# A change to a kernel

A Trainium2 kernel in raw Bass. Each change is traced through the code before it is run; then its result is given, and at the end why.

## The inputs

From the reference program:

~~~python
D_MODEL = 2048
BATCH = 1
SEQ = 256
DEPTH = 1
BLOCK = 128
N_BRANCH = 4
BRANCH_W = D_MODEL // 4
A_HEADS = 4
A_HD = BRANCH_W // (2 * A_HEADS)
B_WIDTH = BRANCH_W
B_BLOCKS = 8
B_CONV = 4
B_C = 8.0
C_HEADS = 4
C_HD = BRANCH_W // C_HEADS
D_HEADS = 8
D_KV = 2
D_GROUP = D_HEADS // D_KV
D_HD = BRANCH_W // D_HEADS
WINDOW = 128
D_FF = -(-8 * D_MODEL // (3 * 256)) * 256
IN_SIZES = (
    2 * A_HEADS * A_HD, 2 * A_HEADS * A_HD, 2 * A_HEADS * A_HD,
    B_WIDTH, B_WIDTH,
    C_HEADS * C_HD, C_HEADS * C_HD, C_HEADS * C_HD, C_HEADS,
    D_HEADS * D_HD, D_KV * D_HD, D_KV * D_HD,
    N_BRANCH * D_MODEL,
)
IN_COLS = sum(IN_SIZES)
RMS_EPS = 1e-6
NEG_INF = -1e30
HEAD_DIM = 128
N_MEM = 256
GRID_W = 64
DIL_PAIRS = ((128, 1), (512, 4), (2048, 16))
A_HEADS_PER_GROUP = 2
A_HEADS_2 = A_HEADS_PER_GROUP * len(DIL_PAIRS)
A_BLOCK = 64
B_Q_HEADS = 6
B_KV_HEADS = 2
B_QBLOCK = 128
ROPE_THETA = 10000.0
N_BRANCH_2 = 3
REL_BUCKETS = 32
REL_MAX_DIST = 1024
def setup_inputs(seed=0):
    out = dict(first_inputs(seed))
    for name, value in second_inputs(seed + 1).items():
        if name != "x":
            out[name + "_2"] = value
    return out
def setup_inputs(seed=0):
    import zlib
    import numpy as np
    out = dict(_drawn_inputs(seed))
    spreads = {}
    factors = {'b_gate': 8.0,
     'diff_lk1': 3.684,
     'diff_lq2': 3.863,
     'diff_subln': 5.655,
     'lru_ba': 8.0,
     'lru_bx': 8.0,
     'swa_sinks': 8.0,
     'norm_ffn': 3.802,
     'g_mix_2': 5.373,
     'g_qa_2': 8.0,
     'g_ka_2': 8.0,
     'g_qb_2': 8.0,
     'g_kb_2': 8.0,
     'g_mem_2': 8.0,
     'g_qc_2': 8.0,
     'g_kc_2': 8.0,
     'g_ffn_2': 8.0}
    for name, (base, spread) in spreads.items():
        noise = np.random.default_rng([zlib.crc32(name.encode()), seed]).standard_normal(out[name].shape)
        drawn = base * np.exp(spread * noise) if base else spread * noise
        out[name] = jnp.asarray(drawn.astype(out[name].dtype))
    for name, factor in factors.items():
        out[name] = (out[name] * factor).astype(out[name].dtype)
    return out
~~~

## The kernel

This version passes the check below. Parts that the changes do not touch are left out, as marked.

~~~python
import math
from contextlib import ExitStack
import numpy as np
import concourse.bass as bass
from concourse import mybir
F32 = mybir.dt.float32
F32R = mybir.dt.float32r
BF16 = mybir.dt.bfloat16
ALU = mybir.AluOpType
ACT = mybir.ActivationFunctionType
AX = mybir.AxisListType.X
P = 128
SEQ = 256
D = 2048
KT = D // P
BW = 512
NB = D // BW
D_FF = 5632
FF_PARTS = (6, 5)
CHUNK_KT = 4
HALF_KT = 2
RAW_SLOTS, PART_SLOTS = 3, 4
AHEAD = 3
# ... lines 24 to 26 left out
KB = 1024
SPANS = ((0, P), (P, 3 * P))
class Block:
    def __init__(self, label, name, b, k0, kn, cols, left, frees=1):
        self.label, self.name, self.b, self.k0, self.kn, self.cols = label, name, b, k0, kn, cols
        self.left, self.frees = left, frees
def stream_plan():
    full = lambda label, name, b, left, **kw: Block(label, name, b, 0, KT, BW, left, **kw)
    plan = [full(f"keep{b}", "w_in", b, "u") for b in range(5)]
# ... lines 36 to 42 left out
    def ffn(mark, gate, up, down, left):
        blocks, block = [], 0
# ... lines 45 to 54 left out
    for n, (y, tiles) in enumerate((("y_cross", 4), ("y_gqa", 6), ("y_dil", 2))):
# ... lines 56 to 63 left out
        self.blocks = stream_plan()
        self.at = {b.label: i for i, b in enumerate(self.blocks)}
        self.chunks, self.halves, self.last_half = [], [], []
# ... lines 67 to 81 left out
class Lanes:
    def __init__(self):
        self.movers, self.tasks, self.made, self.took = [], [], {}, []
    def step(self):
        for lane in (self.movers, self.tasks):
            while lane:
                piece = lane[0]
                if piece[2] > 0:
                    piece[2] -= 1
                    piece[3] += 1
                    break
                try:
                    piece[2] = (next(piece[1]) or 1) - 1
                    piece[3] += 1
                    break
                except StopIteration:
                    lane.remove(piece)
                    self.took.append((piece[0], piece[3]))
    def active(self, name):
        return any(piece[0] == name for lane in (self.movers, self.tasks) for piece in lane)
    def finish(self, name):
        while self.active(name):
            self.step()
    def mover(self, name, part):
        self.movers.append([name, part, 0, 0])
    def task(self, name, part):
        self.tasks.append([name, part, 0, 0])
# ... lines 109 to 113 left out
    def until(self, left, k):
        while self.made.get((left, k), 0) < parts_of(left):
            assert self.movers or self.tasks, (left, k)
            self.step()
# ... lines 118 to 150 left out
ROTATE = Steps("lo_a", "lo_b", "lo", "hi_a", "hi_b", "hi")
HEAD_RUNS = {"kc": [("kc", 0, 0, 4)], "qc": [("qc", 0, 0, 4)], "qb": [("qb", 0, 0, 4)],
             "kb": [("qb", 4, 0, 2), ("kb", 0, 2, 4)], "a0": [("qa", 0, 0, 4)],
# ... lines 154 to 159 stand in the diff
    return 2 if left == "y_dil" else 1
def turn_steps(j, left):
    return 2 if j == NB - 1 and left in ("m", "m2", "v", "v2") else 4
def walk(plan, lanes, stream, evacuate, part):
    def mover(name, *args):
        lanes.mover(name, part(name.split(":")[0], *args))
    def task(name, *args):
        lanes.task(name, part(name.split(":")[0], *args))
# ... lines 168 to 186 left out
    def residual(blocks, kind, left=None, gain=None):
# ... lines 188 to 194 left out
    def ffn(mark, left, gain):
        block = 0
        for half, n in enumerate(FF_PARTS):
            for j in range(n):
                gate, up = plan[f"{mark}gate{block + j}"], plan[f"{mark}up{block + j}"]
                stream(gate)
                if j:
                    lanes.finish(f"hidden_move:{mark}{half}{j - 1}")
                evacuate("ffn_gate", gate, mark, block + j)
                stream(up)
                evacuate("ffn_up", up, gate, mark, block + j)
                mover(f"hidden_move:{mark}{half}{j}", up, f"{mark}hidden{half}", j, block + j)
            last = half == len(FF_PARTS) - 1
# ... lines 208 to 217 stand in the diff
            stream(plan["keep_misc"])
# ... lines 219 to 226 stand in the diff
            task("lru")
        if b == 5:
            task("win")
    task("fox")
    mixing("", 4, ("lru", "diff", "win", "fox"))
    residual([f"out{j}" for j in range(NB)], "out", "v", 1)
    soon("ffn_rows:f1", "f1", at=1)
    task("memory")
# ... lines 235 to 260 left out
class Memory:
    def __init__(self, nc, ctx):
        self.nc = nc
        self.at = (nc.sbuf_base + 31) // 32 * 32
        x, raw = self.region(16 * KB), self.region(RAW_SLOTS * 8 * KB)
        hi, lo = self.region(PART_SLOTS * 4 * KB), self.region(PART_SLOTS * 4 * KB)
        u, r, q = self.region(32 * KB), self.region(48 * KB), self.region(48 * KB)
        spot = self.spot
        self.resid = spot("resid", x, 0, [2, D])
        self.raw = spot("raw", raw, 0, [RAW_SLOTS, CHUNK_KT * BW])
        self.w_hi = spot("w_hi", hi, 0, [PART_SLOTS, HALF_KT * BW], F32R)
        self.w_lo = spot("w_lo", lo, 0, [PART_SLOTS, HALF_KT * BW], F32R)
        self.ident, self.diag_mask = self.small("ident", [P]), self.small("diag_mask", [P])
# ... lines 274 to 284 left out
        self.left = {}
        for name, base, kb, tiles in (("u", u, 0, KT), ("v", u, 0, KT), ("u2", u, 0, KT), ("v2", u, 0, KT),
                                      ("m", r, 0, KT), ("m2", r, 0, KT), ("f1hidden0", r, 0, 24),
                                      ("f1hidden1", r, 0, 24), ("f2hidden0", r, 0, 24), ("f2hidden1", r, 0, 24),
                                      ("mem", q, 8, KT), ("y_lru", q, 24, 4), ("y_diff", q, 32, 4),
                                      ("y_win", q, 40, 4), ("y_fox", r, 40, 4), ("y_cross", q, 36, 4),
                                      ("y_gqa", q, 24, 6), ("y_dil", q, 44, 2)):
# ... lines 292 to 301 left out
        self.keep = (self.lxT, self.lgT, self.aqT, self.akT, self.av, self.dqT, self.cqT, self.ckT, self.cv)
# ... lines 303 to 311 left out
        self.work, self.work2, self.xc = (spot("lru_work", q, 16, [4, SEQ]), spot("lru_work2", q, 20, [4, SEQ]),
                                          spot("xc", q, 24, [4, SEQ]))
        self.gate = [spot(f"gate{i}", q, 4 * i, [2, BW]) for i in range(2)]
        self.mixed = spot("mixed", q, 8, [2, D])
# ... lines 316 to 322 stand in the diff
        self.dest = {"qa": spot("qaT", r, 0, [6, SEQ]), "ka": spot("kaT", r, 6, [6, SEQ]),
                     "qb": spot("qbT", r, 18, [6, SEQ]), "kb": spot("kbT", r, 24, [2, SEQ]),
                     "qc": spot("qcT", r, 28, [4, SEQ]), "kc": spot("kcT", r, 32, [4, SEQ])}
# ... lines 326 to 357 left out
    def spot(self, name, base, kb, shape, dtype=F32):
        return self.nc.alloc_sbuf_tensor_at(name, [P, *shape], dtype, offset=base + int(kb * KB))
# ... lines 360 to 366 left out
    def stage_of(self, heads):
        return self.stage_m if heads == "kc" else self.stage[(HEADS.index(heads) + 1) % 2]
# ... lines 369 to 377 stand in the diff
    "x_squares", "q_scales", "keep_turned",
    "lru_dve", "lru_pe", "lru_act", "lam_landed", "diff_pe", "diff_dve", "diff_act", "diff_squares", "diff_root",
    "win_pe", "win_dve", "win_act", "fox_pe", "fox_dve", "fox_act", "sums_stored", "sums_landed",
    "bias_landed0", "bias_landed1", "gate_tanh", "mixed_added", "ffn_tanh", "ffn_scales", "v_squares", "u2_squares", "v2_squares",
    "mem_landed", "mem_squares", "gain12_done", "q_gain_done",
    "onehots_landed", "bias_rows_summed", "bias_rows_copied", "bias_rows_stored", "bias_spread",
# ... lines 384 to 390 stand in the diff
def columns_of(view, j):
    return view[:, j * BW:(j + 1) * BW]
def sync_program(e, m, s, plan, dram, out):
    def load_chunk(c):
        name, b, k, n, cols = plan.chunks[c]
        if c >= RAW_SLOTS:
            e.wait_ge(s["w_lo_done"], plan.last_half[c - RAW_SLOTS] + 1)
# ... lines 398 to 414 stand in the diff
        e.wait_ge(s["token0_done"], j + 1)
        e.dma_start(columns_of(out[0], j), columns_of(m.resid[:, 0, :], j)).then_inc(s["tokens_stored"], 16)
        e.wait_ge(s[f"acc_freed{b.slot}"], b.after)
        e.dma_start(columns_of(out[1], j), columns_of(m.resid[:, 1, :], j)).then_inc(s["tokens_stored"], 16)
    e.wait_ge(s["tokens_stored"], 16 * 2 * NB)
def pool_program(e, m, s, dram):
    scaled = [0]
    def inverse_root(o, squares, n, done):
        scaled[0] += 1
        e.tensor_scalar(o, squares, 1.0 / n, EPS, ALU.mult, ALU.add).then_inc(s["pool_scaled"], 1)
        e.wait_ge(s["pool_scaled"], scaled[0])
# ... lines 426 to 433 left out
    e.memset(m.ones[:, :], 1.0).then_inc(s["filled"], 1)
    e.memset(m.minus_half[:, :], -0.5).then_inc(s["filled"], 1)
    e.wait_ge(s["filled"], 2)
# ... lines 437 to 442 stand in the diff
                     ("table", m.table[0:32, :]),
                     ("lru_gate_w", m.gate_w[:, :, :])):
        e.dma_start(to, dram[name]).then_inc(s["consts_landed"], 16)
    e.dma_start(m.sink_rows[:, :], dram["sinks"].partition_broadcast(P)).then_inc(s["consts_landed"], 16)
    e.dma_start(m.lam_vec[:, :, :].rearrange("p a b -> p (a b)"), dram["lam_vectors"].partition_broadcast(P)).then_inc(
# ... lines 448 to 453 left out
    e.dma_start(dram["scratch_sums"], m.cfT[0:4, :]).then_inc(s["sums_stored"], 16)
    e.wait_ge(s["sums_stored"], 16)
    e.dma_start(m.sums_all[:, :, :].rearrange("p a b -> p (a b)"),
                dram["scratch_sums"].rearrange("a b -> (a b)").unsqueeze(0).partition_broadcast(P)).then_inc(
        s["sums_landed"], 16)
    row_root(1, m.row_scale["f1"][0])
    for j in range(NB):
        if j:
            e.wait_ge(s["mem_lo"], CHUNK_KT * j)
            e.wait_ge(s["mem_squares"], 2 * j)
        e.dma_start(m.memT[:, :, :], dram["memT"][:, CHUNK_KT * j:CHUNK_KT * (j + 1), :]).then_inc(s["mem_landed"], 16)
        for t in range(2):
            e.dma_start(m.mem_in[:, t, :], columns_of(dram["mem"][t], j)).then_inc(s["mem_landed"], 16)
    row_root(2, m.r_mem)
    def final_row(j):
        e.dma_start(m.final_row[j % 2][:, :],
                    dram["norm_final"][0:1, j * BW:(j + 1) * BW].partition_broadcast(P)).then_inc(
            s[f"final_row_landed{j % 2}"], 16)
    e.wait_ge(s["mem_lo"], KT)
    e.dma_start(m.onehots[0:33, :, :], dram["c_onehots"].rearrange("g p c -> p g c")).then_inc(s["onehots_landed"], 16)
    for g in range(3):
        e.wait_ge(s["bias_rows_copied"], g + 1)
        e.dma_start(dram["scratch_rows"][2 * g:2 * g + 2, :], m.bias_rows[0:2, :]).then_inc(s["bias_rows_stored"], 16)
        e.wait_ge(s["bias_rows_stored"], 16 * (g + 1))
        for h in (2 * g, 2 * g + 1):
            e.dma_start(dram["scratch_bias"][h], dram["scratch_rows"][h:h + 1, :].partition_broadcast(P)).then_inc(
# ... lines 480 to 484 left out
    e.dma_start(m.rope[:, :, :, :], dram["c_rope"]).then_inc(s["rope_landed"], 16)
    e.dma_start(m.head_gain_rows[:, :, :].rearrange("p a b -> p (a b)"),
                dram["head_gain_rows"].partition_broadcast(P)).then_inc(s["rope_landed"], 16)
# ... lines 488 to 496 left out
    for i in range(4):
        hh, qt = divmod(i, 2)
        if i >= 2:
            e.wait_ge(s["dil_pe"], DIL_PE("turn1", i - 2))
        for g in range(3):
            rows = dram["scratch_bias"][2 * g + hh]
# ... lines 503 to 505 left out
def tensor_program(e, m, s, plan):
    lanes = Lanes()
    ready, seen = {}, {}
    bank_free = [None] * 4
    turn = {"task": 0, "moved": 0}
    head_ready = {}
    def need(pair):
        sem, value = pair
        if seen.get(sem, 0) < value:
            seen[sem] = value
            e.wait_ge(s[sem], value)
    def freed(b):
        return (f"acc_freed{b.slot}", b.after)
    def task_bank():
        i = 2 + turn["task"] % 2
        turn["task"] += 1
        if bank_free[i]:
            need(bank_free[i])
        return i, m.bank[i]
    def matmul(o, w, x, start=True, stop=True):
        return e.matmul(o, w, x, start=start, stop=stop, skip_group_check=True)
    def transposes(o, tiles, done):
        need(("ident_landed", 16))
# ... lines 529 to 534 stand in the diff
        v = m.acc[b.slot]
# ... lines 536 to 547 stand in the diff
                for t in range(2):
                    o = v[:, t, 0:b.cols]
                    mm = matmul(o, tile(lhi, t), whi, first, last)
                    mm = matmul(o, tile(lhi, t), wlo, False, last)
                    mm = matmul(o, tile(llo, t), whi, False, last)
            mm.then_inc(s["half_read"], 1)
            lanes.step()
    def evacuate(kind, b, *more):
        pass
    def moved(left, j):
        yield turn_steps(j, left)
        turn["moved"] += 1
        tiles = range(4 * j, 4 * j + 4)
        lanes.wrote(left, tiles)
# ... lines 562 to 578 stand in the diff
        yield 1 + 4 + 3 + 16 + 1
        for n in range(4):
            i, bank = task_bank()
            need(("consts_landed", 16 * 10))
            need(("lru_dve", LRU_DVE("conv33")))
# ... lines 584 to 593 left out
    def paired_scores(o, q, k, done):
        for qt, (a, b) in enumerate(SPANS):
            for n in range(2):
                rows = slice(64 * n, 64 * n + 64)
                mm = matmul(o[n][:, a:b], q[rows, qt * P:(qt + 1) * P], k[rows, 0:b - a], qt == 0)
        mm.then_inc(s[done], 1)
    def banded_scores(o, q, k, done):
        for qt, (a, b) in enumerate(SPANS):
            mm = matmul(o[:, a:b], q[:, qt * P:(qt + 1) * P], k[:, 0:b - a], qt == 0)
        mm.then_inc(s[done], 1)
# ... lines 604 to 607 left out
    def diff():
# ... lines 609 to 636 left out
    def win():
# ... lines 638 to 642 left out
        for j in range(4):
# ... lines 644 to 658 left out
            for kv in range(2):
                rows = slice(64 * kv, 64 * kv + 64)
                mm = banded_av(bank[rows, :], m.dv, m.probT[kv], rows)
# ... lines 662 to 665 left out
    def fox():
# ... lines 667 to 693 left out
    def gate_tanh(b, q):
# ... lines 695 to 729 left out
        yield 12 if name in ("qb", "kb") else 7
        for kind, _, _, _ in HEAD_RUNS[name]:
            head_ready[kind] = ("heads_done", HEADS.index(name) + 1)
    def dense(name, n_heads, group, norms):
# ... lines 734 to 739 left out
        for h in range(n_heads):
# ... lines 741 to 745 left out
            for qt in range(2):
                mm = matmul(bank[:, qt * SEQ:(qt + 1) * SEQ], m.dest[kind][:, h, qt * P:(qt + 1) * P],
                            m.dest[keys][:, kv, :], qt == 0)
            mm.then_inc(s[f"{name}_pe"], 1)
# ... lines 750 to 766 left out
    def dil():
# ... lines 768 to 770 left out
        for n in range(4):
            hh, qt = divmod(n, 2)
            for g in range(3):
# ... lines 774 to 776 left out
                matmul(bank[:, 0:SEQ], m.dest["qa"][:, 2 * g + hh, qt * P:(qt + 1) * P],
                       m.dest["ka"][:, 2 * g + hh, :]).then_inc(s["dil_pe"], 1)
# ... lines 779 to 785 left out
                transposes(bank, [tile(flat, 3 * half + a) for a in range(3)], "dil_pe")
# ... lines 787 to 790 left out
            need(freed(plan["in2_3"]))
            need(freed(plan["in2_4"]))
            for a in range(6):
                g, st = divmod(a, 2)
                mm = matmul(bank[:, 0:P], m.va[:, st, (2 * g + hh) * P:(2 * g + hh + 1) * P],
                            m.probdT[n % 2][:, g, st, :], a == 0, a == 5)
            mm.then_inc(s["dil_pe"], 1)
            yield
# ... lines 799 to 805 stand in the diff
    walk(plan, lanes, stream, evacuate, lambda name, *args: work[name](*args))
    return lanes.took
def scalar_program(e, m, s, plan, dram):
    lanes = Lanes()
    turn = {"moved": 0, "split": 0, "junk": None, "head_squares": 0}
    def activate(o, a, func, **kw):
        return e.activation(o, a, func, **kw)
    def scaled(o, a, scale):
        return e.activation(o, a, ACT.Copy, scale=scale)
    def square_sum(a, o, done, value):
        if turn["junk"]:
            e.wait_ge(s[turn["junk"][0]], turn["junk"][1])
# ... lines 818 to 829 stand in the diff
            e.activation(m.w_hi[:, n % PART_SLOTS, 0:HALF_KT * cols],
                         m.raw[:, c % RAW_SLOTS, o * cols:(o + HALF_KT) * cols], ACT.Copy).then_inc(s["w_hi_done"], 1)
            turn["split"] += 1
    def bias_in(b, q):
        assert not lanes.active("lru")
# ... lines 835 to 853 left out
    def evacuate(kind, b, *more):
        v = m.acc[b.slot]
        freed = s[f"acc_freed{b.slot}"]
        if kind == "keep":
            n = more[0]
            to, scale = m.keep[n], {2: m.r_q64, 5: m.r_q64, 6: m.r_q128}.get(n, m.r_mix)
            e.wait_ge(s["half_read"], b.done)
# ... lines 861 to 869 left out
            scaled(to[:, 1, :], v[:, 1, :], scale[:, 1:2]).then_inc(freed, 1)
        elif kind == "keep_misc":
            e.wait_ge(s["half_read"], b.done)
            e.wait_ge(s["filled"], 4)
# ... lines 874 to 879 left out
        elif kind == "scaled_gate":
            q = more[0]
            e.wait_ge(s["half_read"], b.done)
# ... lines 883 to 892 left out
        elif kind == "ffn_gate":
            mark, i = more
            half_r = m.row_scale[mark][1]
            e.wait_ge(s["half_read"], b.done)
            if i == 0:
                e.wait_ge(s["ffn_scales"], 2 if mark == "f1" else 4)
            e.wait_ge(s["moved_lo"], turn["moved"])
# ... lines 900 to 902 left out
        elif kind == "heads":
            name = more[0]
            row_scale = m.r_mem if name == "mem0" else m.r12
            e.wait_ge(s["half_read"], b.done)
# ... lines 907 to 914 left out
        elif kind == "values":
# ... lines 916 to 919 left out
            e.wait_ge(s["half_read"], b.done)
# ... lines 921 to 924 left out
    def moved(left, j, turned, gain=None):
        yield turn_steps(j, left)
        turn["moved"] += 1
        hi = m.left[left][0]
        e.wait_ge(s["moved_turned"], turn["moved"])
        if gain is None:
            i = activate(hi[:, 4 * j:4 * j + 4, :], turned[:, :, :], ACT.Copy)
        else:
            for k in range(4 * j, 4 * j + 4):
                i = scaled(hi[:, k, :], turned[:, k - 4 * j, :], m.gain(gain, k))
        i.then_inc(s["moved_hi"], 1)
        lanes.wrote(left, range(4 * j, 4 * j + 4))
        yield
# ... lines 938 to 967 stand in the diff
        yield 1 + 4 + 3 + 16 + 1
        for n in range(4):
# ... lines 970 to 980 left out
        activate(m.work[:, :, :], m.decay[:, :, :], ACT.Exp).then_inc(s["lru_act"], 1)
# ... lines 982 to 988 left out
        activate(m.work[:, :, :], m.work[:, :, :], ACT.Sqrt).then_inc(s["lru_act"], 1)
# ... lines 990 to 994 left out
        activate(m.left["y_lru"][0][:, :, :], m.work[:, :, :], ACT.Copy).then_inc(s["lru_act"], 1)
# ... lines 996 to 1005 left out
    def diff():
        for h in range(4):
# ... lines 1008 to 1021 left out
            scaled(m.y_tok[h % 2][:, :, :], bank[:, 0:SEQ].rearrange("p (a b) -> p a b", a=2), 1.0).then_inc(
# ... lines 1023 to 1026 left out
            scaled(m.left["y_diff"][0][:, h, :], bank[:, 0:SEQ], m.diff_cols[:, 0:1]).then_inc(s["diff_act"], 1)
            lanes.wrote("y_diff", [h])
            yield
    def win():
# ... lines 1031 to 1055 left out
    def fox():
# ... lines 1057 to 1077 left out
    def gate_tanh(b, q):
# ... lines 1079 to 1131 left out
    def heads(name, b):
# ... lines 1133 to 1138 left out
        if name == "kc":
            e.wait_ge(s["q_gain_done"], 1)
            e.wait_ge(s["consts_landed"], 16 * 10)
# ... lines 1142 to 1150 left out
    def dense(name, n_heads, group, norms):
# ... lines 1152 to 1154 left out
        for h in range(n_heads):
# ... lines 1156 to 1171 left out
            e.wait_ge(s[f"{name}_pe"], DENSE_PE("turn", h))
            scaled(pT[:, :, :], bank[:, :].rearrange("p (a b) -> p a b", a=2), 1.0).then_inc(s[f"{name}_act"], 1)
# ... lines 1174 to 1177 left out
            activate(m.left[f"y_{name}"][0][:, h, :], bank[:, 0:SEQ], ACT.Copy).then_inc(s[f"{name}_act"], 1)
            lanes.wrote(f"y_{name}", [h])
            yield
    def dil():
# ... lines 1182 to 1184 left out
        for n in range(4):
# ... lines 1186 to 1193 left out
            e.wait_ge(s["dil_dve"], DIL_DVE("max", n))
            activate(flat, flat, ACT.Exp, bias=stat[:, 0:1], accum_out=stat[:, 2:3]).then_inc(s["dil_act"], 1)
            yield 3
            for half in range(2):
                bank = task_bank()
                e.wait_ge(s["dil_pe"], DIL_PE(f"turn{half}", n))
                scaled(turned[:, 384 * half:384 * (half + 1)], bank[:, 0:384], 1.0).then_inc(s["dil_act"], 1)
            yield
            bank = task_bank()
            yield
            e.wait_ge(s["dil_pe"], DIL_PE("av", n))
# ... lines 1205 to 1217 stand in the diff
    walk(plan, lanes, stream, evacuate, lambda name, *args: work[name](*args))
    return lanes.took
def vector_program(e, m, s, plan):
    lanes = Lanes()
    turn = {"split": 0, "moved": 0, "bank": 0, "total": 0}
    def tt(o, a, b, op):
        return e.tensor_tensor(o, a, b, op)
    def ts(o, a, s1, op0, s2=None, op1=None):
        return e.tensor_scalar(o, a, s1, None, op0) if op1 is None else e.tensor_scalar(o, a, s1, s2, op0, op1)
# ... lines 1227 to 1235 stand in the diff
                s["w_lo_done"], 1)
            turn["split"] += 1
    def stream(b):
        for j in range(b.n):
            split_ahead(b.first + j)
            for i in range(HALF_KT):
                lanes.until(b.left, HALF_KT * j + i)
            lanes.step()
    def evacuate(kind, b, *more):
        v = m.acc[b.slot]
        freed = s[f"acc_freed{b.slot}"]
        if kind == "biased_gate":
# ... lines 1248 to 1250 left out
            e.wait_ge(s["half_read"], b.done)
            stt(gate[:, 1, :], v[:, 1, :], m.r_mix[:, 1:2], gate[:, 0, :], ALU.mult, ALU.add)
            stt(gate[:, 0, :], v[:, 0, :], m.r_mix[:, 0:1], gate[:, 0, :], ALU.mult, ALU.add).then_inc(freed, 1)
        elif kind == "branch":
# ... lines 1255 to 1260 left out
            else:
                e.wait_ge(s["gate_tanh"], q + 1)
            e.wait_ge(s["half_read"], b.done)
# ... lines 1264 to 1269 left out
            if n:
                e.wait_ge(freed, b.after)
                if n > 1:
                    e.wait_ge(s["mixed_added"], (12 if mark else 0) + NB * (n - 2) + c + 1)
# ... lines 1274 to 1282 stand in the diff
                    i = tt(x, v[:, t, :], x, ALU.add)
                if kind == "out_tokens" and t == 0:
                    i.then_inc(s["token0_done"], 1)
            i.then_inc(freed, 1)
        elif kind == "ffn_gate":
# ... lines 1288 to 1292 left out
        elif kind == "ffn_up":
# ... lines 1294 to 1298 left out
            e.wait_ge(s["half_read"], b.done)
            stt(sig[:, 0, :], sig[:, 0, :], half_r2[:, 0:1], v[:, 0, :], ALU.mult, ALU.mult)
            stt(sig[:, 1, :], sig[:, 1, :], half_r2[:, 1:2], v[:, 1, :], ALU.mult, ALU.mult).then_inc(freed, 1)
    def turn_squares(tokens, turned, steps, done):
        squares = tokens.rearrange("p t (m n b) -> p t m n b", m=4, n=4)
        to = turned[:, :, :].rearrange("p m (t i b) -> p t m i b", t=2, i=4)
        for n in range(16):
            i, f = divmod(n, 4)
            mm = e.transpose(to[32 * f:32 * f + 32, :, :, i, :], squares[32 * i:32 * i + 32, :, :, f, :])
            if n == 15:
                mm.then_inc(s[done], 1)
            if (n + 1) % (16 // steps) == 0:
                yield
    def moved(left, j, tokens, turned, gain=None):
        yield from turn_squares(tokens, turned, turn_steps(j, left), "moved_turned")
        turn["moved"] += 1
        hi, lo = m.left[left]
        e.wait_ge(s["moved_hi"], turn["moved"])
        if gain is None:
            tiles = slice(4 * j, 4 * j + 4)
# ... lines 1319 to 1329 left out
    def row_total(squares, done, value):
        e.wait_ge(s[done], value)
        tt_total = e.tensor_reduce(m.totals[turn["total"]], squares.rearrange("p (t j) -> p t j", j=NB), AX, ALU.add)
        tt_total.then_inc(s["row_total"], 1)
        turn["total"] += 1
    def take_low(left, source, gain, k, hi_done, lo_done):
        hi, lo = m.left[left]
        e.wait_ge(s[hi_done], k + 1)
# ... lines 1338 to 1354 stand in the diff
        e.wait_ge(s["lam_landed"], 16)
        for i in range(2):
            tt(m.lam_vec[:, 2 * i, :], m.lam_vec[:, 2 * i, :], m.lam_vec[:, 2 * i + 1, :], ALU.mult).then_inc(done, 1)
            e.wait_ge(done, at(f"prod{i}"))
            e.tensor_reduce(lam[:, i:i + 1], m.lam_vec[:, 2 * i, :], AX, ALU.add).then_inc(done, 1)
        yield
        e.wait_ge(s["diff_act"], DIFF_ACT("lam"))
        tt(lam[:, 2:3], lam[:, 1:2], lam[:, 0:1], ALU.subtract).then_inc(done, 1)
        e.wait_ge(done, at("lam_diff"))
        ts(m.lam_col, lam[:, 2:3], -LAM_INIT, ALU.add).then_inc(done, 1)
        e.wait_ge(s["consts_landed"], 16 * 10)
# ... lines 1366 to 1371 stand in the diff
        steps = [n]
        def after(i):
# ... lines 1374 to 1396 left out
    def lru():
        done, at = s["lru_dve"], LRU_DVE
        e.wait_ge(s["consts_landed"], 16 * 10)
# ... lines 1400 to 1403 left out
        tt(m.soft_e, m.lru_cols[:, 7, :], m.neg, ALU.min).then_inc(done, 1)
# ... lines 1405 to 1409 left out
        tt(m.soft, m.soft, m.neg, ALU.add).then_inc(done, 1)
# ... lines 1411 to 1435 left out
        stt(m.work[:, :, :], m.work[:, :, :], 1.0, m.work2[:, :, :], ALU.add, ALU.mult).then_inc(done, 1)
        yield 3
        e.wait_ge(s["lru_act"], LRU_ACT("tanh"))
        ts(m.decay[:, :, :], m.work[:, :, :], 1.0, ALU.add).then_inc(done, 1)
        yield 2
        e.wait_ge(done, at("decay"))
        tt(m.work[:, :, :], m.decay[:, :, :], m.decay[:, :, :], ALU.mult).then_inc(done, 1)
        yield 2
        e.wait_ge(done, at("decay2"))
        stt(m.work[:, :, :], m.work[:, :, :], 1.0, m.work2[:, :, :], ALU.add, ALU.mult).then_inc(done, 1)
        yield 2
        e.wait_ge(done, at("loss"))
        ts(m.work[:, :, :], m.work[:, :, :], -1.0, ALU.mult, 2.0 ** -100, ALU.max).then_inc(done, 1)
# ... lines 1449 to 1478 left out
        hi, lo = m.left["y_lru"]
# ... lines 1480 to 1486 left out
    def diff():
        done, at = s["diff_dve"], DIFF_DVE
        gain = m.diff_cols
        for h in range(4):
# ... lines 1491 to 1529 left out
            hi, lo = m.left["y_diff"]
# ... lines 1531 to 1535 left out
    def win():
        done, at = s["win_dve"], WIN_DVE
# ... lines 1538 to 1542 left out
        for j in range(4):
# ... lines 1544 to 1571 left out
            hi, lo = m.left["y_win"]
# ... lines 1573 to 1576 left out
    def fox():
        done, at = s["fox_dve"], FOX_DVE
        rows = slice(0, 36)
# ... lines 1580 to 1608 left out
        for h in range(4):
# ... lines 1610 to 1627 left out
            hi, lo = m.left["y_fox"]
# ... lines 1629 to 1632 left out
    def gate_tanh(b, q):
# ... lines 1634 to 1647 left out
        left, first = ("v", 0) if mark == "f1" else ("v2", 2)
# ... lines 1649 to 1693 left out
    def heads(name, b):
# ... lines 1695 to 1706 left out
        def rotate(t):
# ... lines 1708 to 1712 left out
            x0, x1, work = pairs[:, :, :, 0], pairs[:, :, :, 1], m.rope_work[:, :, :]
# ... lines 1714 to 1720 left out
            e.wait_ge(done, at("lo", k))
            tt(work, x1, cos, ALU.mult).then_inc(done, 1)
            e.wait_ge(done, at("hi_b", k))
            tt(outs[:, :, :, 1], outs[:, :, :, 1], work, ALU.add).then_inc(done, 1)
# ... lines 1725 to 1728 left out
        if rotary:
# ... lines 1730 to 1735 left out
            e.wait_ge(s["rotate"], ROTATE("hi", n - 3))
# ... lines 1737 to 1743 left out
    def dense(name, n_heads, group, norms):
# ... lines 1745 to 1747 left out
        done = s[f"{name}_dve"]
        for h in range(n_heads):
# ... lines 1750 to 1762 left out
            hi, lo = m.left[f"y_{name}"]
            e.wait_ge(s[f"{name}_act"], DENSE_ACT("y_hi", h))
            tt(lo[:, h, :], bank[:, 0:SEQ], hi[:, h, :].bitcast(F32), ALU.subtract).then_inc(done, 1)
            lanes.wrote(f"y_{name}", [h])
            yield
    def dil():
# ... lines 1769 to 1771 left out
        done, at = s["dil_dve"], DIL_DVE
        for n in range(4):
# ... lines 1774 to 1777 left out
            for g in range(3):
                bank = task_bank()
                e.wait_ge(s["dil_pe"], DIL_PE(f"scores{g}", n))
                tt(p[:, g, :], bank[:, 0:SEQ], p[:, g, :], ALU.add).then_inc(done, 1)
# ... lines 1782 to 1785 left out
            e.wait_ge(s["dil_act"], DIL_ACT("exp", n))
# ... lines 1787 to 1795 left out
            hi, lo = m.left["y_dil"]
            o = slice(qt * P, (qt + 1) * P)
            e.wait_ge(s["dil_act"], DIL_ACT("y_hi", n))
# ... lines 1799 to 1805 stand in the diff
    walk(plan, lanes, stream, evacuate, lambda name, *args: work[name](*args))
    return lanes.took
def build(nc, dram, out):
    plan = Stream()
# ... lines 1810 to 1830 left out
def blocks(w, width=BW):
# ... lines 1832 to 1834 left out
def column(v):
    return np.ascontiguousarray(v.reshape(-1, P).T)
def constants():
    pos = np.arange(P, dtype=np.float32)
    diff = pos[:, None] - pos[None, :]
# ... lines 1840 to 1868 left out
def lay_out(i):
# ... lines 1870 to 1879 left out
    for k, n in enumerate(order):
        wb = i["w_branch"][0, n]
        a[f"w_branch{k}"] = blocks(wb[pair] if n == 3 else wb)
    a["w_out"] = blocks(i["w_out"][0])
    a["w_ffn_gate"], a["w_ffn_up"] = blocks(i["w_ffn_gate"][0]), blocks(i["w_ffn_up"][0])
    a["w_ffn_down"] = blocks(i["w_ffn_down"][0])
    a["x"] = i["x"].reshape(2, P, D)
# ... lines 1887 to 1892 stand in the diff
    a["lru_cols"] = np.stack([column(i["lru_conv_w"][0, j]) for j in range(4)] +
                             [column(i[n][0]) for n in ("lru_conv_b", "lru_ba", "lru_bx", "lru_lambda")], 1)
    diag = np.zeros((2, 4, P, P), np.float32)
    for g, n in enumerate(("lru_wa", "lru_wx")):
# ... lines 1897 to 1922 left out
def kernel(**inputs):
# ... lines 1924 to 1927 left out
    dram = {n: nc.dram_tensor(f"in_{n}", v.shape, mybir.dt.from_np(v.dtype), kind="ExternalInput").ap()
            for n, v in arrays.items()}
    dram["scratch_bias"] = nc.dram_tensor("scratch_bias", (6, P, BW), F32, kind="Internal").ap()
    dram["scratch_rows"] = nc.dram_tensor("scratch_rows", (6, BW), F32, kind="Internal").ap()
    dram["scratch_sums"] = nc.dram_tensor("scratch_sums", (4, SEQ), F32, kind="Internal").ap()
# ... lines 1933 to 1936 left out
~~~

## The check

Each version is built for the chip and then run in the instruction-level simulator with its race detector on. The run must end, and the outputs must be finite and agree with the reference within bounds. A version can fail by a data race, a semaphore race, a deadlock, NaN or inf, wrong values, a read of memory that it has not written, or a refusal by the build. The simulator fills memory that was never written with NaN and refuses most reads of bytes that still belong to an earlier tile.

## Change 1, to the kernel above

~~~diff
--- before.py
+++ after.py
@@ -154,6 +154,7 @@
              "a1": [("qa", 4, 0, 2), ("ka", 0, 2, 4)], "a2": [("ka", 2, 0, 4)]}
 HEADS = tuple(HEAD_RUNS)
 KEEP_TURNED = (0, 1, 2, 3, 5, 6, 7)
+X_TILES = ((0,), (1,), *((k, k + 1) for k in range(2, KT, 2)))
 BLOCK_HEADS = {"mem0": "kc", "in2_0": "qc", "in2_1": "qb", "in2_2": "kb", "in2_5": "a0", "in2_6": "a1",
                "in2_7": "a2"}
 def parts_of(left):
@@ -208,10 +209,9 @@
             downs = [f"{mark}down{half}{j}" for j in range(NB)]
             residual(downs, "out_tokens" if last and mark == "f2" else "down", left if last else None, gain)
             block += n
-    for j in range(NB):
-        mover(f"x_move:{j}", j)
+    for n, tiles in enumerate(X_TILES):
+        mover(f"x_move:{n}", tiles)
     task("rows")
-    task("lam")
     lanes.step()
     for b in range(9):
         if b == 5:
@@ -219,8 +219,12 @@
             evacuate("keep_misc", plan["keep_misc"])
             task("diff")
         stream(plan[f"keep{b}"])
-        lanes.finish("rows")
-        evacuate("keep", plan[f"keep{b}"], b)
+        if b == 0:
+            task("first_out", plan["keep0"])
+            task("lam")
+        else:
+            lanes.finish("first_out")
+            evacuate("keep", plan[f"keep{b}"], b)
         if b in KEEP_TURNED:
             mover(f"keep_turn:{b}", plan[f"keep{b}"], b)
         if b == 0:
@@ -316,7 +320,8 @@
         self.silu = [spot(f"silu{i}", q, 4 * i, [2, BW]) for i in range(2)]
         self.spare = [spot(f"spare{i}", q, 4 * i, [4, SEQ]) for i in range(2)]
         self.mixed_turned = spot("mixed_turned", q, 24, [4, SEQ])
-        self.xT, self.memT = spot("xT", r, 0, [KT, SEQ]), spot("memT", q, 40, [CHUNK_KT, SEQ])
+        self.x_first = spot("x_first", r, 0, [KT + 2 * SEQ])
+        self.xT, self.memT = spot("xT", r, 4 * KT / KB, [KT, SEQ]), spot("memT", q, 40, [CHUNK_KT, SEQ])
         self.mem_in = spot("mem_in", q, 44, [2, BW])
         self.onehots, self.bias_rows = spot("onehots", q, 40, [3, BW]), spot("bias_rows", q, 46, [BW])
         self.final_row = [spot(f"final_row{i}", q, 40 + 2 * i, [BW]) for i in range(2)]
@@ -369,9 +374,12 @@
     def turned_of(self, heads):
         return self.heads_turned[0 if heads == "kc" else 1]
     def gain(self, which, k):
+        if which == "mix":
+            return self.x_first[:, k:k + 1]
         return self.gain12[:, k:k + 1] if which == "12" else self.gains[:, which, k:k + 1]
 SEMAPHORES = (
-    "ident_landed", "gains_landed", "first_landed", *(f"xT_landed{j}" for j in range(NB)), "consts_landed", "filled", "act_warm",
+    "ident_landed", "gains_landed", "first_landed0", "first_landed1", "first_hi", "first_lo", "x_first_landed",
+    *(f"xT_landed{j}" for j in range(NB)), "consts_landed", "filled", "act_warm",
     *(f"x_landed{t}{j}" for t in range(2) for j in range(NB)), *(f"raw_landed{i}" for i in range(RAW_SLOTS)),
     "w_hi_done", "w_lo_done", "half_read", "acc_freed0", "acc_freed1",
     "u_hi", "u_lo", "mem_hi", "mem_lo", "heads_squared", "heads_done", "moved_turned", "moved_hi", "moved_lo", "row_total", "row_root", "pool_scaled",
@@ -384,7 +392,7 @@
     "final_row_landed0", "final_row_landed1", "normed", "norm_squares", "rope_landed",
     "head_squares", "head_root", "head_scaled", "rotate",
     "cross_pe", "cross_dve", "cross_act", "gqa_pe", "gqa_dve", "gqa_act",
-    "skew_landed0", "skew_landed1", "dil_pe", "dil_dve", "dil_act", "token0_done", "tokens_stored",
+    "skew_landed0", "skew_landed1", "dil_pe", "dil_dve", "dil_act", "token0_done", "token0_read", "tokens_stored",
 )
 def tile(view, j):
     return view[:, j * P:(j + 1) * P]
@@ -398,17 +406,17 @@
         e.dma_start(m.raw[:, c % RAW_SLOTS, 0:n * cols], dram[name][b, :, k * cols:(k + n) * cols]).then_inc(
             s[f"raw_landed{c % RAW_SLOTS}"], 16)
     half = HALF_KT * BW
-    e.dma_start(m.raw[:, 0, 0:half], dram["w_in"][0, :, 0:half]).then_inc(s["first_landed"], 16)
+    for i in range(HALF_KT):
+        e.dma_start(columns_of(m.raw[:, 0, :], i), columns_of(dram["w_in"][0], i)).then_inc(s[f"first_landed{i}"], 16)
     e.dma_start(m.raw[:, 0, half:2 * half], dram["w_in"][0, :, half:2 * half]).then_inc(s["raw_landed0"], 16)
     for j in range(1, NB):
         tiles = slice(CHUNK_KT * j, CHUNK_KT * (j + 1))
         e.dma_start(m.xT[:, tiles, :], dram["xT"][:, tiles, :]).then_inc(s[f"xT_landed{j}"], 16)
-        if j < RAW_SLOTS:
-            load_chunk(j)
+        load_chunk(j)
     for j in range(NB):
         for t in range(2):
             e.dma_start(columns_of(m.resid[:, t, :], j), columns_of(dram["x"][t], j)).then_inc(s[f"x_landed{t}{j}"], 16)
-    for c in range(RAW_SLOTS, len(plan.chunks)):
+    for c in range(NB, len(plan.chunks)):
         load_chunk(c)
     for j in range(NB):
         b = plan[f"f2down1{j}"]
@@ -437,6 +445,8 @@
     e.memset(m.table[32:33, :], 1.0).then_inc(s["filled"], 1)
     e.wait_ge(s["filled"], 3)
     e.memset(m.cf_tok[:, :, :], 0.0).then_inc(s["filled"], 1)
+    e.wait_ge(s[f"x_landed1{NB - 1}"], 16)
+    e.dma_start(m.ident[:, :], dram["c_ident"]).then_inc(s["ident_landed"], 16)
     for name, to in (("c_diag_mask", m.diag_mask[:, :]), ("c_dist_a", m.dist_a[:, :]), ("c_dist_d", m.dist_d[:, :]),
                      ("lru_cols", m.lru_cols[:, :, :]), ("subln_col", m.subln_col[:, :]),
                      ("head_gain_cols", m.head_gain_cols[:, :]), ("fox_bias", m.fox_bias[0:36, :]),
@@ -529,6 +539,19 @@
         for i, a in enumerate(tiles):
             t = e.transpose(o[:, i * P:(i + 1) * P], a, m.ident[:, :])
         t.then_inc(s[done], 1)
+    def last_half(b, v, hi, lo):
+        left_hi, left_lo = m.left[b.left]
+        for t in range(2):
+            for i in range(HALF_KT):
+                kt = b.kn - HALF_KT + i
+                need(ready[b.left, kt])
+                whi, wlo = hi[:, i * b.cols:(i + 1) * b.cols], lo[:, i * b.cols:(i + 1) * b.cols]
+                o, last = v[:, t, 0:b.cols], i == HALF_KT - 1
+                matmul(o, tile(left_hi[:, kt, :], t), whi, False, last)
+                matmul(o, tile(left_hi[:, kt, :], t), wlo, False, last)
+                mm = matmul(o, tile(left_lo[:, kt, :], t), whi, False, last)
+            mm.then_inc(s["half_read" if t else "token0_read"], 1)
+        lanes.step()
     def stream(b):
         if b.before:
             need((f"acc_freed{b.slot}", b.before))
@@ -536,12 +559,18 @@
         left_hi, left_lo = m.left[b.left]
         for j in range(b.n):
             h = b.first + j
-            e.wait_ge(s["w_lo_done"], h + 1)
+            if h:
+                e.wait_ge(s["w_lo_done"], h + 1)
             hi, lo = m.w_hi[:, h % PART_SLOTS, :], m.w_lo[:, h % PART_SLOTS, :]
+            if h == len(plan.halves) - 1:
+                last_half(b, v, hi, lo)
+                continue
             for i in range(HALF_KT):
                 kt = HALF_KT * j + i
                 first, last = kt == 0, kt == b.kn - 1
                 lanes.until(b.left, kt)
+                if h == 0:
+                    need(("w_lo_done" if i else "first_lo", 1))
                 need(ready[b.left, kt])
                 whi, wlo = hi[:, i * b.cols:(i + 1) * b.cols], lo[:, i * b.cols:(i + 1) * b.cols]
                 lhi, llo = left_hi[:, kt, :], left_lo[:, kt, :]
@@ -562,17 +591,19 @@
         for k in tiles:
             ready[left, k] = ("moved_lo", turn["moved"])
         yield
-    def x_move(j):
-        for k in range(CHUNK_KT * j, CHUNK_KT * (j + 1)):
+    def x_move(tiles):
+        for k in tiles:
             ready["u", k] = ("u_lo", k + 1)
             lanes.wrote("u", [k])
         yield
     def rows():
-        yield 7
+        yield 10
+    def first_out(b):
+        yield
     def lam():
         yield 2
     def keep_turn(block, b):
-        yield 8
+        yield 8 if b else 9
     def turned(b):
         return ("keep_turned", KEEP_TURNED.index(b) + 1)
     def lru():
@@ -799,7 +830,7 @@
             bank_free[i] = ready["y_dil", hh] = ("dil_dve", DIL_DVE("y_lo", n))
             lanes.wrote("y_dil", [hh])
             yield
-    work = {"x_move": x_move, "rows": rows, "lam": lam, "keep_turn": keep_turn, "lru": lru, "diff": diff, "win": win, "fox": fox, "gate_tanh": gate_tanh,
+    work = {"x_move": x_move, "rows": rows, "first_out": first_out, "lam": lam, "keep_turn": keep_turn, "lru": lru, "diff": diff, "win": win, "fox": fox, "gate_tanh": gate_tanh,
             "mixed_move": mixed_move, "row_squares": row_squares, "resid_move": resid_move, "ffn_rows": ffn_rows,
             "hidden_move": hidden_move, "memory": memory, "final_rows": final_rows, "table": table, "norm": norm,
             "heads": heads, "dense": dense, "dil": dil}
@@ -818,12 +849,18 @@
         e.activation(m.junk[:, 0:a.shape[1]], a, ACT.Square, accum_out=o).then_inc(s[done], 1)
         turn["junk"] = (done, value)
     def split_ahead(h):
-        while turn["split"] < min(h + min(AHEAD, h + 1) + 1, len(plan.halves)):
+        while turn["split"] < min(h + min(AHEAD, h // 2) + 1, len(plan.halves)):
             n = turn["split"]
             c, o, cols = plan.halves[n]
             if n == 0:
-                e.wait_ge(s["first_landed"], 16)
-            elif o == 0 or n == 1:
+                for i in range(HALF_KT):
+                    lanes.until("u", i)
+                    e.wait_ge(s[f"first_landed{i}"], 16)
+                    e.activation(columns_of(m.w_hi[:, 0, :], i), columns_of(m.raw[:, 0, :], i), ACT.Copy).then_inc(
+                        s["w_hi_done" if i else "first_hi"], 1)
+                turn["split"] = 1
+                continue
+            if o == 0 or n == 1:
                 e.wait_ge(s[f"raw_landed{c % RAW_SLOTS}"], 16 * (c // RAW_SLOTS + 1))
             if n >= PART_SLOTS:
                 e.wait_ge(s["half_read"], n - PART_SLOTS + 1)
@@ -938,30 +975,37 @@
     def task_bank():
         turn["bank"] = turn.get("bank", -1) + 1
         return m.bank[2 + turn["bank"] % 2]
-    def x_move(j):
-        if j == 0:
+    def x_move(tiles):
+        if tiles[0] == 0:
+            e.wait_ge(s["x_first_landed"], 16)
+        elif tiles[0] == 2:
+            e.wait_ge(s["xT_landed0"], 16)
             e.wait_ge(s["gains_landed"], 16)
-        e.wait_ge(s[f"xT_landed{j}"], 16)
-        for k in range(CHUNK_KT * j, CHUNK_KT * (j + 1)):
-            scaled(m.left["u"][0][:, k, :], m.xT[:, k, :], m.gain(0, k)).then_inc(s["u_hi"], 1)
+        elif tiles[0] % CHUNK_KT == 0:
+            e.wait_ge(s[f"xT_landed{tiles[0] // CHUNK_KT}"], 16)
+        for k in tiles:
+            scaled(m.left["u"][0][:, k, :], m.xT[:, k, :], m.gain("mix", k)).then_inc(s["u_hi"], 1)
             lanes.wrote("u", [k])
         yield
     def rows():
-        yield
+        yield 5
         for j in range(NB):
-            yield
             for t in range(2):
                 e.wait_ge(s[f"x_landed{t}{j}"], 16)
                 square_sum(columns_of(m.resid[:, t, :], j), m.squares_x[:, NB * t + j:NB * t + j + 1],
                            "x_squares", 2 * j + t + 1)
-        yield 2
+            yield
+        yield
+    def first_out(b):
+        evacuate("keep", b, 0)
+        yield
     def lam():
         yield
         e.wait_ge(s["diff_dve"], DIFF_DVE("sum1"))
         activate(m.attn[3][:, 0:2], m.attn[3][:, 0:2], ACT.Exp).then_inc(s["diff_act"], 1)
         yield
     def keep_turn(block, b):
-        yield 8
+        yield 8 if b else 9
     def lru():
         e.wait_ge(s["lru_dve"], LRU_DVE("e"))
         activate(m.soft_e, m.soft_e, ACT.Exp).then_inc(s["lru_act"], 1)
@@ -1205,13 +1249,13 @@
             activate(m.left["y_dil"][0][:, hh, qt * P:(qt + 1) * P], bank[:, 0:P], ACT.Copy).then_inc(s["dil_act"], 1)
             lanes.wrote("y_dil", [hh])
             yield
+    e.dma_start(m.x_first[:, :], dram["x_first"]).then_inc(s["x_first_landed"], 16)
+    e.dma_start(m.xT[:, 2:CHUNK_KT, :], dram["xT"][:, 2:CHUNK_KT, :]).then_inc(s["xT_landed0"], 16)
     e.dma_start(m.gains[:, :, :], dram["gains"]).then_inc(s["gains_landed"], 16)
-    e.dma_start(m.xT[:, 0:CHUNK_KT, :], dram["xT"][:, 0:CHUNK_KT, :]).then_inc(s["xT_landed0"], 16)
-    e.dma_start(m.ident[:, :], dram["c_ident"]).then_inc(s["ident_landed"], 16)
     e.wait_ge(s["filled"], 2)
     scaled(m.junk[:, 0:16], m.minus_half[:, :], 1.0).then_inc(s["act_warm"], 1)
     turn["junk"] = ("act_warm", 1)
-    work = {"x_move": x_move, "rows": rows, "lam": lam, "keep_turn": keep_turn, "lru": lru, "diff": diff, "win": win, "fox": fox, "gate_tanh": gate_tanh,
+    work = {"x_move": x_move, "rows": rows, "first_out": first_out, "lam": lam, "keep_turn": keep_turn, "lru": lru, "diff": diff, "win": win, "fox": fox, "gate_tanh": gate_tanh,
             "mixed_move": mixed_move, "row_squares": row_squares, "resid_move": resid_move, "ffn_rows": ffn_rows,
             "hidden_move": hidden_move, "memory": memory, "final_rows": final_rows, "table": table, "norm": norm,
             "heads": heads, "dense": dense, "dil": dil}
@@ -1227,9 +1271,18 @@
     def stt(o, a, c, b, op0, op1):
         return e.scalar_tensor_tensor(o, a, c, b, op0, op1)
     def split_ahead(h):
-        while turn["split"] < min(h + min(AHEAD, h + 1) + 1, len(plan.halves)):
+        while turn["split"] < min(h + min(AHEAD, h // 2) + 1, len(plan.halves)):
             n = turn["split"]
             c, o, cols = plan.halves[n]
+            if n == 0:
+                for i in range(HALF_KT):
+                    lanes.until("u", i)
+                    e.wait_ge(s["w_hi_done" if i else "first_hi"], 1)
+                    tt(columns_of(m.w_lo[:, 0, :], i), columns_of(m.raw[:, 0, :], i),
+                       columns_of(m.w_hi[:, 0, :], i).bitcast(F32), ALU.subtract).then_inc(
+                        s["w_lo_done" if i else "first_lo"], 1)
+                turn["split"] = 1
+                continue
             hi, lo = m.w_hi[:, n % PART_SLOTS, 0:HALF_KT * cols], m.w_lo[:, n % PART_SLOTS, 0:HALF_KT * cols]
             e.wait_ge(s["w_hi_done"], n + 1)
             tt(lo, m.raw[:, c % RAW_SLOTS, o * cols:(o + HALF_KT) * cols], hi.bitcast(F32), ALU.subtract).then_inc(
@@ -1274,9 +1327,14 @@
                 tt(m.mixed[:, :, cs], m.mixed[:, :, cs], gate[:, :, :], ALU.add).then_inc(s["mixed_added"], 1)
         elif kind in ("out", "down", "out_tokens"):
             j = more[0]
-            e.wait_ge(s["half_read"], b.done)
+            if b is plan.blocks[-1]:
+                e.wait_ge(s["token0_read"], 1)
+            else:
+                e.wait_ge(s["half_read"], b.done)
             for t in range(2):
                 x = columns_of(m.resid[:, t, :], j)
+                if t and b is plan.blocks[-1]:
+                    e.wait_ge(s["half_read"], b.done)
                 if kind == "out":
                     i = stt(x, v[:, t, :], 0.5, x, ALU.mult, ALU.add)
                 else:
@@ -1338,17 +1396,19 @@
         stt(lo[:, k, :], source, m.gain(gain, k), hi[:, k, :].bitcast(F32), ALU.mult, ALU.subtract).then_inc(
             s[lo_done], 1)
         lanes.wrote(left, [k])
-    def x_move(j):
-        for k in range(CHUNK_KT * j, CHUNK_KT * (j + 1)):
-            take_low("u", m.xT[:, k, :], 0, k, "u_hi", "u_lo")
+    def x_move(tiles):
+        for k in tiles:
+            take_low("u", m.xT[:, k, :], "mix", k, "u_hi", "u_lo")
         yield
     def rows():
-        yield 6
+        yield 9
         row_total(m.squares_x, "x_squares", 8)
         yield
         e.wait_ge(s["row_root"], 1)
         ts(m.r_q64, m.r_mix, 64 ** -0.5, ALU.mult)
         ts(m.r_q128, m.r_mix, 128 ** -0.5, ALU.mult).then_inc(s["q_scales"], 1)
+    def first_out(b):
+        yield
     def lam():
         done, at = s["diff_dve"], DIFF_DVE
         lam, gain = m.attn[3], m.diff_cols
@@ -1366,6 +1426,8 @@
         ts(gain[:, 0:1], m.subln_col[:, :], 1.0 - LAM_INIT, ALU.mult).then_inc(done, 1)
         yield
     def keep_turn(block, b):
+        if b == 0:
+            yield
         e.wait_ge(s[f"acc_freed{block.slot}"], block.after)
         yield from turn_squares(m.keep_tok[KEEP_TURNED.index(b) % 2][:, :, :], m.keep[b], 8, "keep_turned")
     def log1p(o, a, v, v2, done, n):
@@ -1799,7 +1861,7 @@
             tt(lo[:, hh, o], bank[:, 0:P], hi[:, hh, o].bitcast(F32), ALU.subtract).then_inc(done, 1)
             lanes.wrote("y_dil", [hh])
             yield
-    work = {"x_move": x_move, "rows": rows, "lam": lam, "keep_turn": keep_turn, "lru": lru, "diff": diff, "win": win, "fox": fox, "gate_tanh": gate_tanh,
+    work = {"x_move": x_move, "rows": rows, "first_out": first_out, "lam": lam, "keep_turn": keep_turn, "lru": lru, "diff": diff, "win": win, "fox": fox, "gate_tanh": gate_tanh,
             "mixed_move": mixed_move, "row_squares": row_squares, "resid_move": resid_move, "ffn_rows": ffn_rows,
             "hidden_move": hidden_move, "memory": memory, "final_rows": final_rows, "table": table, "norm": norm,
             "heads": heads, "dense": dense, "dil": dil}
@@ -1887,6 +1949,7 @@
     a["mem"] = i["mem_2"].reshape(2, P, D)
     for to, of in (("xT", i["x"]), ("memT", i["mem_2"])):
         a[to] = of.reshape(SEQ, KT, P).transpose(2, 1, 0)
+    a["x_first"] = np.concatenate([column(i["norm_mix"].reshape(-1)), a["xT"][:, 0:2, :].reshape(P, 2 * SEQ)], 1)
     a["gains"] = np.stack([column(i[n].reshape(-1)) for n in
                            ("norm_mix", "norm_ffn", "norm_final", "g_mix_2", "g_ffn_2", "g_mem_2")], 1)
     a["norm_final"] = i["norm_final"].reshape(1, D)
~~~

### Trace

1. The hunks in order, facts only.
- `X_TILES`: nine groups, (0,), (1,), (2,3) up to (14,15).
- `walk`: nine `x_move` movers. `lam` is queued later. Block keep0 is evacuated by a new task, `first_out`, and keep1 onward calls `lanes.finish("first_out")`.
- `Memory`: `x_first` at r+0, 528 fp32 = 2112 bytes. `xT` moves from r+0 to r+64 bytes.
- `gain("mix", k)` reads `x_first[:, k:k+1]`.
- Semaphores: `first_landed` becomes two, and `first_hi`, `first_lo`, `x_first_landed` and `token0_read` are new.
- Sync: the first half of raw slot 0 comes as two DMAs; chunk 3 is loaded before the `x` loads.
- Pool: loads `ident` after `x_landed13`.
- Tensor: `last_half`; split waits for half 0; yield counts.
- Scalar: half 0 is split per tile; the lookahead is `h // 2`; `rows`, `first_out`, and the start DMAs change.
- Vector: the same split, the last block's evacuation in two waits, `take_low` with "mix", one extra yield in `keep_turn` for b 0.
- Host: `a["x_first"]`.

2. Does the aliased input hold the right bytes? `column(norm_mix)` is [128,16] and `xT[:, 0:2, :]` is [128,512], so `x_first` is [128,528]. Bytes 0 to 64 are gains; 64 to 2112 are tiles 0 and 1, exactly `xT[:, 0:2, :]` at its new base. The second DMA writes `xT[:, 2:4, :]` from byte 64+2048 = 2112. The two writes are disjoint and every tile is written. Tile 0 waits for `x_first_landed` 16; tile 2 for `xT_landed0`; tiles 4, 8 and 12 for `xT_landed1` to 3. Vector reads after `u_hi` k+1, so it inherits each landing.

3. `xT` now ends at r+16448, 64 bytes further. Who owns r+16 KB? The lines placing `keep` and several constants are left out. If a turned or token keep buffer is there, it is first written after `half_read` 8, which needs `u_lo` 16, after every read of `xT`. A constant there would collide, but no printed line places one there.

4. Half 0 semaphores. Scalar: tile 0 increments `first_hi`, tile 1 `w_hi_done`. Vector waits for each, then increments `first_lo` and `w_lo_done`. Half 1 waits for `w_hi_done` 2 and raises `w_lo_done` to 2. Each half therefore still contributes one to each running count. Tensor needs `first_lo` 1 at i=0 and `w_lo_done` 1 at i=1. Raw tile i waits for its own `first_landed{i}`; columns 1024 to 2047 for `raw_landed0` 16; chunk 3 brings that to 32, which half 6 awaits.

5. Can Sync's `load_chunk(3)` deadlock with `rows`? It waits for `w_lo_done` 2, and the `x` loads stand behind it. Scalar's stream loop is left out, but the printed loops on Tensor and Vector step once per half. On that pattern: step 1 does tile 0; the until inside half 0 makes step 2, tile 1; step 3 follows half 0. The half 1 split is issued before step 4. `rows` begins with `yield 5`, so its first `x_landed00` wait is in step 6. Both halves are out by then, Vector can reach 2, and Sync goes on.

6. The new lookahead gives limits 1, 2, 4, 5, 7, 8, 10 for h 0 to 6. Half n from 4 waits for `half_read` n-3. At h=4 the last n is 6, needing 3, meaning halves 0 to 2; their splits and `u` tiles were already issued. In the steady state n=h+3 needs h, again earlier halves only.

7. Do step counts agree between engines? `rows`: Tensor 10; Scalar 5+4+1 = 10; Vector 9+1 = 10. `first_out`: 1 on each. `lam`: 2 on each. `keep_turn:0`: 9, 9, 1+8 = 9. `x_move`: 1 on each.

8. Is the late evacuation of keep0 sound? keep0 ends at step 10. Scalar sums squares in steps 6 to 9; Vector's `row_total` comes in step 10 and waits for `x_squares` 8. In step 11 `rows` ends and `first_out` evacuates on Scalar. Vector's `keep_turn:0` only yields in step 11 and waits for `acc_freed` in step 12, so the extra yield keeps that wait behind the `row_root` work. Vector owes Scalar nothing at that point but the row total. keep1 uses the other accumulator slot if slots alternate (that line is left out); in any case a reuse waits for `b.before`.

9. Could `lru` meet a turn not yet issued on Vector's own queue? Before, it began with `keep_turn:0`, whose final increment fell in `lru`'s 8th step. Now `lam` takes steps 12 and 13, `lru` starts at 14, and the increment is in 19, `lru`'s 6th step. The margin grows. The turn for keep1 ends in step 27, `lru`'s 14th instead of its 16th.

10. The assertion `assert not lanes.active("lru")` in `bias_in` is the other side: `lru` ends about three steps later relative to the streams. The full length of `lru` is not printed. The nine keep streams and `keep_misc` pass before `fox` is queued, about 80 steps, against 25 plus the tail. That leaves room on the printed counts, though it is not proved.

11. Pool and `ident`: `x_landed13` depends on Sync, which depends on `w_lo_done` 2, never on Pool's later work except through early fills. `transposes` still needs `ident_landed` 16. Counts of `consts_landed` are unchanged.

12. The last half. The f2 second part has 20 tiles, so kt is 18, 19, as the loop would give. All tiles were needed by earlier down blocks, so skipping `lanes.until` leaves `ready` filled. `w_lo_done` is awaited before the call. Token 0's six matmuls end in `token0_read`, token 1's in `half_read`; per half `half_read` still rises once. Vector reads `v[:, 0, :]` while Tensor writes `v[:, 1, :]`. Is that a PSUM collision? Each token row is 512 fp32, one 2 KiB bank, so the banks differ; the Trainium skill's PSUM page makes the hazard bank by quadrant. Before token 1, `half_read` at `b.done` is awaited.

13. Raw slot 0 reuse: chunk 3 waits for `w_lo_done` 2 from Vector, whose two half 0 subtractions precede on a queue the skill's PSUM page calls strict FIFO, and each of them waited for Scalar's reading of the same columns. That closes the write.

14. Operands: `x_first[:, k:k+1]` is a [P,1] fp32 scalar for Scalar and Vector, legal, starting in partition 0. The semaphore list gains five names.

15. Weighing: no fault follows from printed lines. The riskiest new access is Vector's read of token 0's accumulator during Tensor's last matmuls, closed by `token0_read` and separate banks. What remains is unseen: the neighbour at r+16 KB and the `lru` assertion. The forecast is a pass.

Verdict before the run: it passes the check (chance of passing: 85 in 100).

### Result

The version read memory that it had not written, or went out of bounds.

~~~text
RuntimeError: Attempt to read data for sbuf tensor xT_148 (id: 105) accessed memory that's potentially conflicting with
  - x_first_147 (line 364, 
~~~

## Trying a fix

The message, cut after "(line 364, ", refuses a read of `xT_148` because the bytes conflict with `x_first_147`; 364 is the line of `x_first`'s allocation, the return in `spot`. `x_first` covers r+0 to r+2112 and `xT` starts at r+64, so they share 2048 bytes: tiles 0 and 1. Scalar's DMA fills those bytes through `x_first`, but `x_move` reads `m.xT[:, k, :]` on Scalar and in Vector's `take_low`. Step 2 checked the values and missed whose bytes they are. The two `spot` lines set this off. A repair has to let one tensor own the gains and every tile, with the load and both reads going through it. Doing so at the allocation serves both engines and every DMA, where redirecting tiles 0 and 1 would need a branch at each reader.

~~~diff
--- before.py
+++ after.py
@@ -321,6 +321,8 @@
         self.spare = [spot(f"spare{i}", q, 4 * i, [4, SEQ]) for i in range(2)]
         self.mixed_turned = spot("mixed_turned", q, 24, [4, SEQ])
-        self.x_first = spot("x_first", r, 0, [KT + 2 * SEQ])
-        self.xT, self.memT = spot("xT", r, 4 * KT / KB, [KT, SEQ]), spot("memT", q, 40, [CHUNK_KT, SEQ])
+        x_in = spot("x_in", r, 0, [KT + KT * SEQ])
+        self.x_first = x_in[:, 0:KT + 2 * SEQ]
+        self.xT = x_in[:, KT:KT + KT * SEQ].rearrange("p (k s) -> p k s", k=KT)
+        self.memT = spot("memT", q, 40, [CHUNK_KT, SEQ])
         self.mem_in = spot("mem_in", q, 44, [2, BW])
         self.onehots, self.bias_rows = spot("onehots", q, 40, [3, BW]), spot("bias_rows", q, 46, [BW])
~~~

Both names become views of one tensor of 4112 fp32, so tiles 0 and 1 are written and read under one owner. Addresses, byte counts and semaphores stay as they were, and the file already slices and rearranges such views. The end stays at r+16448, so a neighbour placed at r+16 KB in a left-out line could still show next, as could a left-out use of `xT` as a tensor. Neither is seen in print; a pass is likelier. Chance of passing: 82 in 100.

The patched version passed the check.

The run confirms that one tensor with two views passes and that neither worry of the forecast came true; the patched version was not run on a chip. Addresses, loads and waits are unchanged, so the patch only quiets the check and gives up nothing. "A repair has to let one tensor own the gains and every tile" is too strong: reading tiles 0 and 1 through `x_first` would give them one owner too.

## Why change 1 failed

The deciding rule comes from the check: most reads of bytes that still belong to another tensor are refused, whatever values they hold. Before the change the tiles of `xT` were loaded and read under that one name.

On a chip the addresses hold the intended values, and the read is ordered by `x_first_landed` 16, after which the DMA's data has landed (Trainium skill, DMA: Bandwidth & Descriptors). For this overlap only the checker objects.

The trace in hindsight. Step 2 went wrong. It asked "Does the aliased input hold the right bytes?" and closed on "The two writes are disjoint and every tile is written." The arithmetic (64, 2112) was right, but it assumed that a write under `x_first` counts for a read under `xT`. The stated check "refuses most reads of bytes that still belong to an earlier tile", and the two `spot` calls, each reaching `alloc_sbuf_tensor_at` under its own name, were printed before the run.

Step 14 is right about `x_first[:, k:k+1]`, whose bytes 0 to 64 lie outside `xT` and are written and read under one name, but it did not test the operand `m.xT[:, k, :]` for tiles 0 and 1. Step 15's "no fault follows from printed lines" is therefore false, and it named token 0's accumulator as the riskiest access instead of this one.

Step 15 left the neighbour at r+16 KB and the `lru` assertion open. The patched version still ends at r+16448 and keeps the new step counts, and it passed, so neither fails this check.

To carry over. When a change places two named tensors over shared bytes and fills them through one, check under which name each read of those bytes is made; matching addresses and a semaphore wait do not satisfy a simulator that tracks ownership by tensor. Views of one allocation do, and so do reads through the tensor that wrote the bytes.
